# A change to a kernel

A Trainium2 kernel in Tile. Each change is traced through the code before it is run; then its result is given, and at the end why.

## The inputs

From the reference program:

~~~python
D_MODEL = 1024
BATCH = 1
SEQ = 512
DEPTH = 1
GRID_W = 64
CTX_LEN = 256
NA_HEAD_DIM = 64
N_NA_HEADS = (D_MODEL // 2) // NA_HEAD_DIM
NA_WIDTH = N_NA_HEADS * NA_HEAD_DIM
NA_WIN_H = 8
NA_WIN_W = 16
NA_QBLOCK_W = 16
NA_KSPAN_W = NA_QBLOCK_W + NA_WIN_W
ROPE_BASE = 10000.0
HG_DK = 128
HG_DV = 128
N_HG_HEADS = (D_MODEL // 2) // HG_DV
HG_KEY_WIDTH = N_HG_HEADS * HG_DK
HG_WIDTH = N_HG_HEADS * HG_DV
HG_CHUNK = 32
MIX_WIDTH = NA_WIDTH + HG_WIDTH
IN_COLS = 3 * NA_WIDTH + 3 * HG_KEY_WIDTH + 2 * HG_WIDTH
N_EXPERTS = 16
EC_CAPACITY_FACTOR = 2
D_EXPERT = ((8 * D_MODEL // 3 + 63) // 64) * 64
RMS_EPS = 1e-6
kernel_name = 'hybrid_na_hgrn2_ec_diffusion_block'
_drawn_inputs = setup_inputs
def setup_inputs(seed: int = 0) -> dict:
    key = jax.random.key(seed)
    ks = jax.random.split(key, 19)
    nrm = jax.random.normal
    d = D_MODEL
    f32 = jnp.float32
    return {
        'x': nrm(ks[0], (BATCH, SEQ, d), f32),
        'c': nrm(ks[1], (BATCH, d), f32),
        'ctx': nrm(ks[2], (BATCH, CTX_LEN, d), f32),
        'c_ctx': nrm(ks[3], (d,), f32),
        'w_mod': 0.5 * d ** -0.5 * nrm(ks[4], (DEPTH, d, 6 * d), f32),
        'b_mod': 0.01 * nrm(ks[5], (DEPTH, 6 * d), f32),
        'g_pre1': 1.0 + 0.05 * nrm(ks[6], (DEPTH, d), f32),
        'g_post1': 1.0 + 0.05 * nrm(ks[7], (DEPTH, d), f32),
        'g_pre2': 1.0 + 0.05 * nrm(ks[8], (DEPTH, d), f32),
        'g_post2': 1.0 + 0.05 * nrm(ks[9], (DEPTH, d), f32),
        'w_in': d ** -0.5 * nrm(ks[10], (DEPTH, d, IN_COLS), f32),
        'w_out': MIX_WIDTH ** -0.5 * nrm(ks[11], (DEPTH, MIX_WIDTH, d), f32),
        'na_rpb': 0.1 * nrm(ks[12], (DEPTH, N_NA_HEADS, 2 * NA_WIN_H - 1, 2 * NA_WIN_W - 1), f32),
        'hg_lb_logits': 0.5 * nrm(ks[13], (DEPTH + 1, HG_KEY_WIDTH), f32),
        'hg_norm': 1.0 + 0.05 * nrm(ks[14], (DEPTH, HG_DV), f32),
        'w_router': d ** -0.5 * nrm(ks[15], (DEPTH, d, N_EXPERTS), f32),
        'w_gate': d ** -0.5 * nrm(ks[16], (DEPTH, N_EXPERTS, d, D_EXPERT), f32),
        'w_up': d ** -0.5 * nrm(ks[17], (DEPTH, N_EXPERTS, d, D_EXPERT), f32),
        'w_down': D_EXPERT ** -0.5 * nrm(ks[18], (DEPTH, N_EXPERTS, D_EXPERT, d), f32),
    }
def setup_inputs(seed=0):
    import zlib
    import numpy as np
    out = dict(_drawn_inputs(seed))
    spreads = {}
    factors = {'g_post2': 3.807, 'na_rpb': 3.149}
    for name, (base, spread) in spreads.items():
        noise = np.random.default_rng([zlib.crc32(name.encode()), seed]).standard_normal(out[name].shape)
        drawn = base * np.exp(spread * noise) if base else spread * noise
        out[name] = jnp.asarray(drawn.astype(out[name].dtype))
    for name, factor in factors.items():
        out[name] = (out[name] * factor).astype(out[name].dtype)
    return out
~~~

## The kernel

This version passes the check below. Parts that the changes do not touch are left out, as marked.

~~~python
from contextlib import ExitStack
import numpy as np
import concourse.bass as bass
import concourse.tile as tile
from concourse import mybir
from concourse._compat import with_exitstack
F32 = mybir.dt.float32
F32R = mybir.dt.float32r
U32 = mybir.dt.uint32
I32 = mybir.dt.int32
AF = mybir.ActivationFunctionType
OP = mybir.AluOpType
PSUM = bass.MemoryType.PSUM
D = 1024
KT = D // 128
SEQ = 512
CTX = 256
NT = SEQ + CTX
GW = 64
NCB = 4
HG = 4
CH = 32
NE = 16
CAP = 64
DE = 2752
EPS = 1e-6
BIG = 1e30
COLS = {"qn": 0, "kn": 512, "vn": 1024, "qh": 1536, "zf": 2048, "zb": 2560, "ih": 3072, "gh": 3584}
C_ID = 0
C_RC = 128
C_RS = C_RC + 512
C_WIN = C_RS + 512
C_RST = C_WIN + 96
C_MF = C_RST + 512
C_MB = C_MF + 128
C_XF = C_MB + 128
C_XB = C_XF + 192
C_IOTA = C_XB + 192
NCONST = C_IOTA + 64
N_SMALL = 48
def constants():
    c = np.zeros((128, NCONST), np.float32)
    p = np.arange(128)
    c[:, C_ID:C_ID + 128] = np.eye(128, dtype=np.float32)
    t = np.arange(SEQ)
    inv = (np.float32(10000.0) ** (-np.arange(0, 32, 2, dtype=np.float32) / np.float32(32))).astype(np.float32)
    dd = p % 64
    pos = np.where((dd < 32)[:, None], (t // GW)[None, :], (t % GW)[None, :]).astype(np.float32)
    ang = (pos * inv[dd % 16][:, None]).astype(np.float32)
    c[:, C_RC:C_RC + 512] = np.cos(ang)
    sgn = np.where(dd % 32 < 16, -1.0, 1.0).astype(np.float32)
    c[:, C_RS:C_RS + 512] = np.sin(ang) * sgn[:, None]
    qq = p % 16
    for v, (j, c0) in enumerate(((0, 0), (1, 8), (3, 32))):
        q = 16 * j + qq
        w0 = np.clip(q - 8, 0, GW - 16)
        kc = c0 + np.arange(32)
        inw = (kc[None, :] >= w0[:, None]) & (kc[None, :] < w0[:, None] + 16)
        c[:, C_WIN + 32 * v:C_WIN + 32 * v + 32] = np.where(inw, 0.0, BIG)
    c[:, C_RST:C_RST + 512] = (np.arange(512) % CH != 0)[None, :]
    s = p[:, None]
    k = p[None, :]
    same = s // CH == k // CH
    c[:, C_MF:C_MF + 128] = same & (s <= k)
    c[:, C_MB:C_MB + 128] = same & (s >= k)
    sb = (p // CH)[:, None]
    f = [(i, 1) for i in (1, 2, 3)] + [(i, 2) for i in (2, 3)] + [(3, 3)]
    b = [(0, 3)] + [(i, 2) for i in (0, 1)] + [(i, 1) for i in (0, 1, 2)]
    for n, (i, dist) in enumerate(f):
        c[:, C_XF + 32 * n:C_XF + 32 * n + 32] = sb == i - dist
    for n, (i, dist) in enumerate(b):
        c[:, C_XB + 32 * n:C_XB + 32 * n + 32] = sb == i + dist
    c[:, C_IOTA:C_IOTA + 64] = np.arange(64)[None, :]
    return c
def earlier():
    p = np.arange(128)
    r, q = (p // 16)[:, None], p[:, None]
    rt, qt = (p // 16)[None, :], p[None, :]
    m = [rt <= r] * 3 + [qt < q] + [rt < r] * 3
    return np.stack(m, axis=1).astype(np.float32)
def token_order():
    p = np.arange(128)
    return np.concatenate([(p // 16) * GW + 16 * j + p % 16 for j in range(4)])
@with_exitstack
def moe_block(ctx: ExitStack, tc: tile.TileContext, I, out, dbg=None):
    nc = tc.nc
    dbg = dbg or {}
    V, S, G, T = nc.vector, nc.scalar, nc.gpsimd, nc.tensor
    def pool(name, bufs=1, side=None, space=None):
        kw = {"reuse_waits": "tile"}
        if side:
            kw["side"] = side
        if space:
            kw["space"] = space
        cm = tc.tile_pool(name=name, bufs=bufs, **kw)
        return cm, cm.__enter__()
    def close(cm):
        cm.__exit__(None, None, None)
    dram = tc.dram_tile
    NSLOT = 17
    heap_cm, heap = pool("heap", side="left")
    def big(shape, name, dt=F32):
        return heap.tile(list(shape), dt, name=name, tag="h8", bufs=NSLOT)
    ps = ctx.enter_context(tc.tile_pool(name="ps", bufs=1, space=PSUM))
    def pst(shape, tag, bufs):
        return ps.tile(list(shape), F32, name=tag, tag=tag, bufs=bufs)
    def mmt(shape=(128, 512)):
        return pst(shape, "mm", 2)
    def aux(shape=(128, 512)):
        return pst(shape, "aux", 4)
    def otl(shape=(128, 512)):
        return pst(shape, "o", 2)
    side, side2 = [], []
    def tick(n=1, of=side):
        for _ in range(n):
            while of:
                try:
                    next(of[0])
                    break
                except StopIteration:
                    of.pop(0)
    def slot(n=3):
        tick(n)
        tick(1, side2)
    def drain():
        while side2:
            tick(1, side2)
        while side:
            tick()
    cst_cm, cst = pool("cst", side="left")
    cc = cst.tile([128, NCONST], F32, name="cc")
    small = cst.tile([128, N_SMALL], F32, name="small")
    nc.sync.dma_start(small, I["small"])
    nc.sync.dma_start(cc[:, 0:128], I["consts"][:, 0:128])
    ident = cc[:, C_ID:C_ID + 128]
    pm05 = cst.tile([128, 8], F32, name="pm05")
    G.memset(pm05, -0.5)
    sc32 = cst.tile([128, KT, 32], F32, name="sc32")
    G.memset(sc32, 0.0)
    zero1 = cst.tile([128, 1], F32, name="zero1")
    G.memset(zero1, 0.0)
    zero = zero1.to_broadcast([128, 256])
    one1 = cst.tile([128, 1], F32, name="one1")
# ... lines 144 to 147 left out
    onec = cst.tile([128, 2], F32, name="onec")
    G.memset(onec, 0.0)
    G.memset(onec[0:64, 1:2], 1.0)
    thirty = cst.tile([128, 2], F32, name="thirty")
    G.memset(thirty, D ** 0.5)
    G.memset(thirty[64:128, 0:1], 1.0)
    def rnorm_of(ss0, ss1, rs):
        V.tensor_scalar(rs, ss0, ss1, D * EPS, op0=OP.add, op1=OP.add)
        G.tensor_tensor(rs, rs, pm05[:, 0:1], op=OP.pow)
    def rstd_of(ss, rs, n, of=D):
        V.tensor_scalar(rs, ss, 1.0 / of, EPS, op0=OP.mult, op1=OP.add)
        G.tensor_tensor(rs, rs, pm05[:, 0:n], op=OP.pow)
    e_cm, ep = pool("early", side="right")
    xt = []
    def load_x(i):
        if i % 2 == 0:
            load_x.two = big((128, 2, D), f"x{i}")
        x = load_x.two[:, i % 2]
        src = I["x"][i * 128:(i + 1) * 128, :] if i < 4 else I["ctx"][(i - 4) * 128:(i - 3) * 128, :]
        nc.sync.dma_start(x, src)
        xt.append(x)
# ... lines 169 to 177 left out
    def load(u):
        if u < len(ulist):
            name, half = ulist[u]
            c0 = COLS[name] + 256 * half
            raws[u] = big((128, KT, 256), "wraw")
            nc.sync.dma_start(raws[u], I["w_in"][:, c0:c0 + 256].rearrange("(k p) c -> p k c", p=128))
    def split(u):
        if u < len(ulist):
            raw = raws.pop(u)
            hi = big((128, KT, 256), "whi", F32R)
            lo = big((128, KT, 256), "wlo", F32R)
            S.activation(hi, raw, AF.Copy)
            V.tensor_sub(lo, raw, hi.bitcast(F32))
            wparts[u] = hi, lo
    def begin(u):
        split(u + 1)
        load(u + 2)
        return wparts.pop(u)
    load(0)
    sgc = cst.tile([128, 16], F32, name="sgc")
# ... lines 198 to 200 left out
    ss = cst.tile([128, 6], F32, name="ss")
    rs = cst.tile([128, 6], F32, name="rs")
    junk = ep.tile([128, D], F32, name="junk")
    def norm_x(i):
        S.activation(junk, xt[i], AF.Square, accum_out=ss[:, i:i + 1])
        rstd_of(ss[:, i:i + 1], rs[:, i:i + 1], 1)
        V.tensor_scalar(xt[i], xt[i], rs[:, i:i + 1], None, op0=OP.mult)
    def load_half(b):
        wm = []
        for k in range(KT):
            if k % 2 == 0:
                wm2 = big((128, 2, 2, 512), "wm")
            wm.append(wm2[:, k % 2])
            nc.sync.dma_start(wm[k], I["w_mod"][k * 128:(k + 1) * 128, 0:2048].rearrange(
                "p (n c) -> p n c", n=2)[:, :, 512 * b:512 * b + 512])
        return wm
    def mod_half(pm, wm, k):
        for n in range(4):
            T.matmul(pm[32 * n:32 * n + 32, :], sc32[:, k, :], wm[k][:, n // 2, (n % 2) * 256:(n % 2) * 256 + 256],
                     start=(k == 0), stop=(k == KT - 1), tile_position=(0, 32 * n))
# ... lines 221 to 227 left out
    xT = [ep.tile([128, NT], F32, name=f"xT{k}") for k in range(KT)]
    for k in range(KT):
        pl = aux()
        for i in range(4):
            T.transpose(pl[:, i * 128:(i + 1) * 128], xt[i][:, k * 128:(k + 1) * 128], ident)
        S.activation(xT[k][:, 0:512], pl, AF.Copy)
        mod_half(pms[0], wms[0], k)
    for i in range(4, 6):
        load_x(i)
    load(2)
    nc.sync.dma_start(cc[:, 128:], I["consts"][:, 128:])
    modT = cst.tile([128, 2, 16], F32, name="modT")
    hs = cst.tile([128, 2, 8], F32, name="hs")
    def mod_columns(b, pm):
        m1 = ep.tile([128, 256], F32, name=f"m1{b}")
        V.tensor_copy(m1, pm)
        pt = aux((128, 2, 2, 2, 32))
        for q in range(2):
            T.transpose(pt[:, q].rearrange("p v n s -> p (v n s)"), m1[:, q * 128:(q + 1) * 128], ident)
        for s in range(2):
            def at(a):
                return a.rearrange("p (v b n q) -> p b v q n", v=2, b=2, n=2)[:, b]
            for v in range(2):
                V.tensor_add(at(modT[:, s])[:, v], pt[:, :, v, :, s], at(small[:, 24:40])[:, v])
            k = slice(4 * b, 4 * b + 4)
            V.scalar_tensor_tensor(hs[:, s, k], modT[:, s, 8:16][:, k], 1.0, small[:, 16:24][:, k], op0=OP.add, op1=OP.mult)
    hl = [[big((128, 4, 512), f"hl{i}{g}", F32R) for g in range(2)] for i in range(2)]
    hc = [big((128, 8, 256), f"hc{i}", F32R) for i in range(2)]
    def hT(i, k, t0, t1):
        if t0 < 512:
            return hl[i][k // 4][:, k % 4, t0:t1]
        return hc[i][:, k, t0 - 512:t1 - 512]
    def modulated(s, ks, t0, t1):
        for k in ks:
            x = xT[k][:, t0:t1]
            V.tensor_scalar(x, x, hs[:, s, k:k + 1], modT[:, s, k:k + 1], op0=OP.mult, op1=OP.add)
        for k in ks:
            x = xT[k][:, t0:t1]
            S.activation(hT(0, k, t0, t1), x, AF.Copy)
            V.tensor_sub(hT(1, k, t0, t1), x, hT(0, k, t0, t1).bitcast(F32))
    gate = big((128, 4, HG, 128), "gate")
    p2 = [[mmt((128, 2, 256)) for _ in range(2)], [aux((128, 2, 256)) for _ in range(2)]]
    def w2(u):
        return wparts[u]
    def gates(u, k):
        for n, (wx, hx) in enumerate(((0, 0), (1, 0), (0, 1))):
            for t in range(4):
                T.matmul(p2[u][t // 2][:, t % 2], hT(hx, k, t * 128, t * 128 + 128), w2(u)[wx][:, k, :],
                         start=(k == 0 and n == 0 and t % 2 == 0), stop=(k == KT - 1 and n == 2),
                         skip_group_check=True)
# ... lines 278 to 310 left out
    lb = cst.tile([128, HG], F32, name="lb")
    omlb = cst.tile([128, HG], F32, name="omlb")
    lt = cst.tile([128, 4, HG], F32, name="lt")
# ... lines 314 to 321 left out
    def feat(w, f, t0, t1):
        p = mmt((128, t1 - t0))
        a = slice(f * 128, f * 128 + 128)
        n = 0
        for k in range(KT):
            for wx, hx in ((0, 0), (0, 1), (1, 0)):
                T.matmul(p, w[wx][:, k, a], hT(hx, k, t0, t1), start=(n == 0), stop=(n == 3 * KT - 1))
                n += 1
        return p
    def toks(w, t0, p):
        n = 0
        for k in range(KT):
            for wx, hx in ((0, 0), (0, 1), (1, 0)):
                T.matmul(p, hT(hx, k, t0, t0 + 128), w[wx][:, k, :], start=(n == 0), stop=(n == 3 * KT - 1))
                n += 1
# ... lines 337 to 339 left out
    def mod_rest(rows):
        for b in range(2):
            part = big((128, 2048), "part")
            for k in range(KT):
                wm = big((128, 2048), "wm")
                nc.sync.dma_start(wm, I["w_mod"][k * 128:(k + 1) * 128, 2048 * (b + 1):2048 * (b + 2)])
                for c in range(0, 2048, 512):
                    c = slice(c, c + 512)
                    if k == 0:
                        V.tensor_scalar(part[:, c], wm[:, c], sc32[:, k, 0:1], None, op0=OP.mult)
                    else:
                        V.scalar_tensor_tensor(part[:, c], wm[:, c], sc32[:, k, 0:1], part[:, c],
                                               op0=OP.mult, op1=OP.add)
# ... lines 353 to 360 left out
            nc.gpsimd.dma_start(modd[b], r[0:97:32])
    g_cm, gp = pool("hg", side="right")
    hgn = gp.tile([128, 128], F32, name="hgn")
    nc.sync.dma_start(hgn, I["hg_norm"].to_broadcast([128, 128]))
    mixh = big((128, HG, 4, 128), "mixh")
    side2.append(mod_rest(rows))
    rows = None
    def t2k(name, shape=(128, 512)):
        return gp.tile(list(shape), F32, name=name, tag="t2k", bufs=6)
    u = 2
    for half in range(2):
        for t in range(4):
            G.tensor_mul(gate[:, t, 2 * half:2 * half + 2, :], gate[:, t, 2 * half:2 * half + 2, :],
                         hgn[:, None, :].to_broadcast([128, 2, 128]))
    at = []
    for d in range(2):
        a = gp.tile([128, 4, 128], F32, name=f"at{d}")
        G.memset(a, 0.0)
        at.append(a)
    maskf = [cc[:, C_MF:C_MF + 128].bitcast(U32), cc[:, C_MB:C_MB + 128].bitcast(U32)]
    maskx = [cc[:, C_XF:C_XF + 192].bitcast(U32), cc[:, C_XB:C_XB + 192].bitcast(U32)]
    rst = cc[:, C_RST:C_RST + 512]
    def block_order(dst, src):
        return dst.rearrange("p j (r q) -> p r j q", q=16), src.rearrange("p (r j q) -> p r j q", r=8, j=4)
    def chunks(a):
        return a.rearrange("p (n c) -> p n c", c=CH)
    def hgrn_head(h, fks, q, v):
        X = {}
        for d in range(2):
            X[d] = {}
        for d in range(2):
            x, fk = X[d], fks[d]
            x["bb"] = bb = gp.tile([128, NT], F32, name="bb", bufs=2)
# ... lines 394 to 396 left out
            if d:
                bl, bc = bl[:, ::-1], bc[:, ::-1]
            V.tensor_tensor_scan(out=bl, data0=rst, data1=bl, initial=0.0, op0=OP.mult, op1=OP.add)
            V.tensor_tensor_scan(out=bc, data0=one_r, data1=bc, initial=0.0, op0=OP.mult, op1=OP.add)
        yield
        for d in range(2):
            x, bb = X[d], X[d]["bb"]
            x["ee"] = ee = t2k("ee")
            S.activation(ee, bb[:, 0:512], AF.Exp)
            x["kd"] = kd = gp.tile([128, NT], F32, name="kd", bufs=2)
            S.activation(kd[:, 0:512], bb[:, 0:512], AF.Exp, scale=-1.0)
            last = 512 if d else 767
            S.activation(kd[:, 512:768], bb[:, 512:768], AF.Exp, scale=-1.0, bias=bb[:, last:last + 1])
        yield
        for d in range(2):
            x, fk = X[d], fks[d]
            ee, kd = x["ee"], x["kd"]
            x["qx"] = qx = gp.tile([128, 4, 224], F32, name="qx", bufs=2)
# ... lines 415 to 418 left out
            e = gp.tile([128, 4, 4], F32, name="e", bufs=2)
            pre = gp.tile([128, 4, 4], F32, name="pre", bufs=2)
            suf = gp.tile([128, 4, 4], F32, name="suf", bufs=2)
            x["dt"] = dt_ = gp.tile([128, 4], F32, name="dt", bufs=2)
# ... lines 423 to 476 left out
        for d in range(2):
# ... lines 478 to 484 left out
            x["kT"] = kT = gp.tile([128, 5, 128], F32, name="kT", bufs=1)
            S.activation(kT[:, 0:3], pT, AF.Copy)
            S.activation(kT[:, 3:5], pT2, AF.Copy)
            yield
            pS = aux((128, 4, 128))
            T.matmul(pS[:, 3], kT[:, 3], v[:, 4], start=True, stop=False)
            T.matmul(pS[:, 3], kT[:, 4], v[:, 5], start=False, stop=True)
            for n, t in enumerate(order[d][:3]):
                T.matmul(pS[:, n], kT[:, n], v[:, t], start=True, stop=True)
            x["st"] = st = t2k("st", (128, 4, 128))
            V.tensor_copy(st[:, order[d][0]], pS[:, 3])
            for n in range(3):
                a, b = order[d][n], order[d][n + 1]
                V.scalar_tensor_tensor(st[:, b], st[:, a], x["dt"][:, a:a + 1], pS[:, n], op0=OP.mult, op1=OP.add)
            yield
        both = t2k("both", (128, 4, 128))
        V.tensor_add(both, at[0], at[1])
        po = otl((128, 4, 128))
        for t in range(4):
            T.matmul(po[:, t], both[:, t], v[:, t], start=(t == 0), stop=False, skip_group_check=True)
            for d in range(2):
                x = X[d]
                T.matmul(po[:, t], x["qt"][:, t * 128:(t + 1) * 128], x["st"][:, t], start=False, stop=(d == 1),
                         skip_group_check=True)
        yield
        sq = gp.tile([128, 128], F32, name="sq")
        so = gp.tile([128, 4], F32, name="so", bufs=2)
        ro = gp.tile([128, 4], F32, name="ro", bufs=2)
        for t in range(4):
            S.activation(sq, po[:, t], AF.Square, accum_out=so[:, t:t + 1])
        rstd_of(so, ro, 4, 128)
        y = t2k("y", (128, 4, 128))
        for t in range(4):
            V.scalar_tensor_tensor(y[:, t], po[:, t], ro[:, t:t + 1], gate[:, t, h], op0=OP.mult, op1=OP.mult)
        if "hg" in dbg:
            nc.sync.dma_start(dbg["hg"][:, h * 128:(h + 1) * 128].rearrange("(t p) c -> p t c", p=128), y)
        yield
        pY = aux((128, 512))
        for t in range(4):
            T.transpose(pY[:, t * 128:(t + 1) * 128], y[:, t], ident)
        dst, src = block_order(mixh[:, h], pY)
        V.tensor_copy(dst, src)
        yield
    def hgrn_pair(pr, fk, qs, vs):
        S.preload_act_table_set("natural_log_exp_and_others")
        for f in range(2):
            yield from hgrn_head(2 * pr + f, [fk[0][f], fk[1][f]], qs[f], vs[:, :, f * 128:(f + 1) * 128])
    for pr in range(2):
# ... lines 533 to 535 left out
        for f in range(2):
            q = gp.tile([128, 4, 128], F32, name="q", bufs=4)
            p = feat(w, f, 0, 512)
            S.activation(q, p.rearrange("p (t c) -> p t c", t=4), AF.Copy)
            qs.append(q)
            slot()
# ... lines 542 to 544 left out
        for t2 in range(3):
            p = mmt((128, 2, 256))
            for i in range(2):
                toks(w, (2 * t2 + i) * 128, p[:, i])
# ... lines 549 to 551 left out
        for d in range(2):
            w = begin(u)
            u += 1
            for f in range(2):
                k_ = gp.tile([128, NT], F32, name="fk", bufs=4)
                for t0, t1 in ((0, 512), (512, 768)):
                    p = feat(w, f, t0, t1)
                    S.activation(k_[:, t0:t1], p, AF.Sigmoid)
                    if t0:
                        tick(1)
                    else:
                        slot()
                h = 2 * pr + f
                V.tensor_scalar(k_, k_, omlb[:, h:h + 1], lb[:, h:h + 1], op0=OP.mult, op1=OP.add)
                fk[d].append(k_)
        side.append(hgrn_pair(pr, fk, qs, vs))
        qs = vs = fk = None
    rc = cc[:, C_RC:C_RC + 512]
    rsn = cc[:, C_RS:C_RS + 512]
    swap = [(i + 16) % 32 for i in range(32)]
    def rope(src, tile2):
        t1 = tile2("rp1")
        t2 = tile2("rp2")
        V.stream_shuffle(t2, src, mask=swap)
        V.tensor_mul(t1, src, rc)
        G.tensor_mul(t2, t2, rsn)
        return t1, t2
    krot = big((128, 4, 512), "krot")
    kvc = big((128, 2, 4, 256), "kvc")
    kctx = kvc[:, 0]
    vc = kvc[:, 1].rearrange("p a b -> p (a b)").rearrange("p (t f) -> p t f", t=2)
    for half in range(2):
        w = begin(u)
        u += 1
        for f in range(2):
            hp = 2 * half + f
            p = feat(w, f, 0, 512)
            t1, t2 = rope(p, t2k)
            G.tensor_add(krot[:, hp], t1, t2)
            slot()
            p = feat(w, f, 512, 768)
            S.activation(kctx[:, hp], p, AF.Copy)
            tick(1)
    vd = dram([8, 8, 8, 512], F32, name="vd")
# ... lines 596 to 617 left out
    bef = keep.tile([128, 7, 128], F32, name="bef")
    nc.sync.dma_start(bef, I["bef"])
    before = [bef[:, 3 - j:7 - j].rearrange("p b c -> p (b c)") for j in range(4)]
    n_cm, np_ = pool("na", side="right")
# ... lines 622 to 625 left out
    nc.sync.dma_start(vo, vblk[64:448].rearrange("(m p) f -> p m f", p=128))
    def wout(k2):
        raw = big((128, 2, D), "woraw")
        nc.sync.dma_start(raw, I["w_out"][k2 * 256:(k2 + 1) * 256, :].rearrange("(k p) c -> p k c", p=128))
        hi = big((128, 2, D), "wohi", F32R)
        lo = big((128, 2, D), "wolo", F32R)
        S.activation(hi, raw, AF.Copy)
        V.tensor_sub(lo, raw, hi.bitcast(F32))
        return hi, lo
    def outproj(p, lhs, w, n):
        m = 0
        for wx, lx in ((0, 0), (1, 0), (0, 1)):
            for k in range(4):
                T.matmul(p, lhs[lx][:, k], w[k // 2][wx][:, k % 2, n * 512:(n + 1) * 512],
                         start=(m == 0), stop=(m == 11))
                m += 1
    qpl = big((128, 4, 4, 128), "qpl")
    qrot = big((128, 4, 4, 128), "qrot")
    def n2k(name):
        return np_.tile([128, 512], F32, name=name, tag="s", bufs=5)
# ... lines 646 to 660 left out
    rpb = np_.tile([128, 8, 272], F32, name="rpb")
    nc.sync.dma_start(rpb, I["rpb"])
    wr = np_.tile([128, KT, NE], F32, name="wr")
    nc.sync.dma_start(wr, I["w_router"].rearrange("(k p) e -> p k e", p=128))
    mhi = big((128, HG, 4, 128), "mhi", F32R)
    mlo = big((128, HG, 4, 128), "mlo", F32R)
    S.activation(mhi, mixh, AF.Copy)
    V.tensor_sub(mlo, mixh, mhi.bitcast(F32))
    mixh = None
    res2 = [big((128, 2, D), f"res{i}") for i in range(2)]
    res = [res2[j // 2][:, j % 2] for j in range(4)]
    def out_state(mhi, mlo):
        wo = [wout(2), wout(3)]
        for j in range(4):
            for n in range(2):
                p = mmt()
                outproj(p, (mhi[:, :, j], mlo[:, :, j]), wo, n)
                S.activation(res[j][:, n * 512:(n + 1) * 512], p, AF.Copy)
                yield
    side.append(out_state(mhi, mlo))
    mhi = mlo = None
    affs = cst.tile([128, 4, NE], F32, name="affs")
    vt = [[ve[:, 0], ve[:, 1]], [vo[:, 0], vo[:, 1]], [vo[:, 1], vo[:, 2]], [ve[:, 2], ve[:, 3]]]
    pos = {}
    biases = [np_.tile([128, 512], F32, name=f"bias{i}") for i in range(2)]
    for b in biases:
        G.memset(b[:, 256:512], 0.0)
    def att_a(j, h):
        c0 = (0, 8, 24, 32)[j]
        off = (16, 8, 8, 0)[j]
        var = (0, 1, 1, 2)[j]
        win = cc[:, C_WIN + 32 * var:C_WIN + 32 * var + 32]
        hp, pa = h // 2, slice(64 * (h % 2), 64 * (h % 2) + 64)
        bias = biases[h % 2]
        G.tensor_sub(bias[:, 0:256].rearrange("p (b r c) -> p r b c", b=4, r=8),
                     win[:, None, :].to_broadcast([128, 8, 32]).rearrange("p r (b c) -> p r b c", c=8),
                     rpb[:, h, off:off + 256].rearrange("p (r b c) -> p r b c", r=8, b=4))
        p = aux()
        kw = krot[pa, hp].rearrange("p (r b c) -> p b r c", r=8, b=8)[:, c0 // 8:c0 // 8 + 4]
        T.matmul(p[:, 0:256], qrot[pa, hp, j], kw, start=True, stop=True)
        T.matmul(p[:, 256:512], qpl[pa, hp, j], kctx[pa, hp], start=True, stop=True)
        s = n2k("s")
        mn = np_.tile([128, 4], F32, name="mn", bufs=4)
        V.tensor_tensor_reduce(out=s, in0=p, in1=bias, op0=OP.add, op1=OP.min, scale=1.0, scalar=3e38,
                               accum_out=mn[:, 1:2])
        S.activation(s, s, AF.Exp, scale=-1.0, bias=mn[:, 1:2], accum_out=mn[:, 2:3])
        return s, mn
    def att_n(s, mn):
        V.reciprocal(mn[:, 3:4], mn[:, 2:3])
        V.tensor_scalar(s, s, mn[:, 3:4], None, op0=OP.mult)
    def att_b(s):
        pT = aux((128, 4, 128))
        for i in range(4):
            T.transpose(pT[:, i], s[:, i * 128:(i + 1) * 128], ident)
        sT = np_.tile([128, 4, 128], F32, name="sT", bufs=3)
        S.activation(sT, pT, AF.Copy)
        return sT
    def att_c(j, h, sT):
        if h == 0:
            pos[j] = otl((128, 4, 128))
        hp, pa = h // 2, slice(64 * (h % 2), 64 * (h % 2) + 64)
        for i in range(4):
            vv = vt[j][i] if i < 2 else vc[:, i - 2]
            T.matmul(pos[j][pa, hp], vv[:, h * 64:(h + 1) * 64], sT[:, i], start=(i == 0), stop=(i == 3))
    wo_na = []
    gs = [big((128, 2, D), f"gs{i}") for i in range(2)]
    g1, sh2, s2 = gs[0][:, 0], gs[0][:, 1], gs[1][:, 0]
    def gain(t, v):
        src = modd.rearrange("b (v h) c -> (b v) (h c)", v=2)[v:v + 1]
        nc.sync.dma_start(t, src.to_broadcast([128, D]))
    for t, v in ((g1, 0), (sh2, 1), (s2, 2)):
        gain(t, v)
    cr = cst.tile([128, NE], F32, name="cr")
    shT = np_.tile([128, KT, 128], F32, name="hT2", bufs=1)
    def shift_logits():
        for k4 in range(2):
            pT = aux((128, 4, 128))
            for i in range(4):
                T.transpose(pT[:, i], sh2[:, (4 * k4 + i) * 128:(4 * k4 + i + 1) * 128], ident)
            V.tensor_copy(shT[:, 4 * k4:4 * k4 + 4], pT)
        yield
        pr_ = aux((128, NE))
        for k in range(KT):
            T.matmul(pr_, shT[:, k], wr[:, k], start=(k == 0), stop=(k == KT - 1))
        V.tensor_copy(cr, pr_)
        yield
    h22 = [big((128, 2, D), f"h2{i}") for i in range(2)]
    h2 = [h22[j // 2][:, j % 2] for j in range(4)]
    def finish(j):
        po = pos.pop(j)
        nhi = np_.tile([128, 4, 128], F32R, name="nhi", bufs=1)
        nlo = np_.tile([128, 4, 128], F32R, name="nlo", bufs=1)
        S.activation(nhi, po, AF.Copy)
        V.tensor_sub(nlo, po, nhi.bitcast(F32))
        xr = np_.tile([128, D], F32, name="xr", bufs=1)
        nc.gpsimd.dma_start(xr, I["xb"][j * 128:(j + 1) * 128, :])
        if not wo_na:
            wo_na.extend([wout(0), wout(1)])
        yield
        m = np_.tile([128, D], F32, name="m", bufs=1)
        mg = np_.tile([128, D], F32, name="mg", bufs=1)
        sj = np_.tile([128, 8], F32, name="sj", bufs=2)
        junk = np_.tile([128, 512], F32, name="junk2", bufs=1)
        for n in range(2):
            c = slice(n * 512, (n + 1) * 512)
            p = mmt()
            outproj(p, (nhi, nlo), wo_na, n)
            V.tensor_add(m[:, c], p, res[j][:, c])
            S.activation(junk, m[:, c], AF.Square, accum_out=sj[:, n:n + 1])
            V.tensor_mul(mg[:, c], m[:, c], g1[:, c])
            yield
        rnorm_of(sj[:, 0:1], sj[:, 1:2], sj[:, 2:3])
        yield
        x1 = res[j]
        xs2 = h2[j]
        for n in range(2):
            c = slice(n * 512, (n + 1) * 512)
            V.scalar_tensor_tensor(x1[:, c], mg[:, c], sj[:, 2:3], xr[:, c], op0=OP.mult, op1=OP.add)
            S.activation(junk, x1[:, c], AF.Square, accum_out=sj[:, 3 + n:4 + n])
            V.tensor_mul(xs2[:, c], x1[:, c], s2[:, c])
            if n:
                rnorm_of(sj[:, 3:4], sj[:, 4:5], sj[:, 5:6])
            yield
        if "x1" in dbg:
            nc.gpsimd.dma_start(dbg["x1"][j * 128:(j + 1) * 128], x1)
        hT2 = np_.tile([128, KT, 128], F32, name="hT2", bufs=1)
        for k4 in range(2):
            pT = aux((128, 4, 128))
            for i in range(4):
                T.transpose(pT[:, i], xs2[:, (4 * k4 + i) * 128:(4 * k4 + i + 1) * 128], ident)
            S.activation(hT2[:, 4 * k4:4 * k4 + 4], pT, AF.Copy)
            yield
        pr_ = aux((128, NE))
        for k in range(KT):
            T.matmul(pr_, hT2[:, k], wr[:, k], start=(k == 0), stop=(k == KT - 1))
        sm = np_.tile([128, 4], F32, name="sm", bufs=2)
        V.scalar_tensor_tensor(affs[:, j], pr_, sj[:, 5:6], cr, op0=OP.mult, op1=OP.add)
        V.tensor_reduce(sm[:, 1:2], affs[:, j], axis=mybir.AxisListType.X, op=OP.max, negate=True)
        S.activation(affs[:, j], affs[:, j], AF.Exp, bias=sm[:, 1:2], accum_out=sm[:, 2:3])
        V.reciprocal(sm[:, 3:4], sm[:, 2:3])
        V.tensor_scalar(affs[:, j], affs[:, j], sm[:, 3:4], None, op0=OP.mult)
        yield
        for n in range(2):
            c = slice(n * 512, (n + 1) * 512)
            V.scalar_tensor_tensor(xs2[:, c], xs2[:, c], sj[:, 5:6], sh2[:, c], op0=OP.mult, op1=OP.add)
        if "h2" in dbg:
            nc.gpsimd.dma_start(dbg["h2"][j * 128:(j + 1) * 128], xs2)
    side.append(shift_logits())
    def ranks(e, row, rk, rows, c0, c1, part):
        n = c1 - c0
        for j in rows:
            a = affs[:, j, e:e + 1]
            junk = keep.tile([128, 512], F32, name="cmp", bufs=1)
            V.tensor_scalar(junk[:, 0:n], row[:, c0:c1], a, 0.0, op0=OP.is_gt, op1=OP.add,
                            accum_out=rk[:, j, part:part + 1])
            V.scalar_tensor_tensor(junk[:, 0:n], row[:, c0:c1], a, before[j][:, c0:c1], op0=OP.is_equal, op1=OP.mult,
                                   accum_out=rk[:, j, part + 1:part + 2])
    def spread(e, row, j0, j1):
        pr_ = aux((128, (j1 - j0) * 128))
        for j in range(j0, j1):
            T.transpose(pr_[:, (j - j0) * 128:(j - j0 + 1) * 128], affs[:, j, e:e + 1].to_broadcast([128, 128]), ident)
        S.activation(row[:, j0 * 128:j1 * 128], pr_, AF.Copy)
    first = {}
    def ranks_first(part):
        if part == 0:
            first["row"] = keep.tile([128, 512], F32, name="row", bufs=1)
            first["rk"] = keep.tile([128, 4, 4], F32, name="rk4")
            G.memset(first["rk"], 0.0)
            spread(0, first["row"], 0, 3)
        else:
            ranks(0, first["row"], first["rk"], range(3), 0, 384, 0)
        yield
    units = [(j, h) for j in range(4) for h in range(8)]
    A, B = {}, {}
    LB, LC = 2, 3
    for n in range(len(units) + LC):
        if n < len(units):
            A[n] = att_a(*units[n])
        if 0 <= n - 1 < len(units):
            att_n(*A[n - 1])
        if 0 <= n - LB < len(units):
            B[n - LB] = att_b(A.pop(n - LB)[0])
        if n - LC >= 0:
            j, h = units[n - LC]
            att_c(j, h, B.pop(n - LC))
            if h == 7:
                side.append(finish(j))
                if j > 1:
                    side.append(ranks_first(j - 2))
        tick()
    drain()
    if "aff" in dbg:
        nc.gpsimd.dma_start(dbg["aff"].rearrange("(t p) e -> p t e", p=128), affs)
    close(n_cm)
    g1 = sh2 = s2 = gs = None
    ctx.enter_context(tc.manual_schedule())
    m_cm, mp = pool("moe", side="right")
    acc = []
    iota = cc[:, C_IOTA:C_IOTA + CAP]
    def one_hot(hot, rk, i):
        rt = mp.tile([128, 4], F32, name="rt", bufs=2)
        V.tensor_reduce(rt, rk, axis=mybir.AxisListType.X, op=OP.add)
        V.tensor_tensor(hot[:, :, i], iota[:, None, :].to_broadcast([128, 4, CAP]),
                        rt[:, :, None].to_broadcast([128, 4, CAP]), op=OP.is_equal)
    def select(e0, out):
        hot = mp.tile([128, 4, 2, CAP], F32, name="hot", bufs=2)
        xT = mp.tile([128, KT, 2, CAP], F32, name="xT", bufs=2)
        back = mp.tile([128, 512], F32R, name="back", bufs=2)
        gt = mp.tile([128, 2], F32, name="gt", bufs=2)
        out.append((xT, back, gt))
        def gather():
            for k4 in range(2):
                pX = aux((128, 4, 2, CAP))
                for k in range(4):
                    for j in range(4):
                        T.matmul(pX[:, k], h2[j][:, (4 * k4 + k) * 128:(4 * k4 + k + 1) * 128], hot[:, j],
                                 start=(j == 0), stop=(j == 3))
                S.activation(xT[:, 4 * k4:4 * k4 + 4], pX, AF.Copy)
                yield
        def gather_one(i):
# ... lines 881 to 885 left out
            xg = keep.tile([128, 512], F32, name="cmp", bufs=1)
# ... lines 887 to 892 left out
        for i in range(2):
# ... lines 894 to 899 left out
            else:
                row = keep.tile([128, 512], F32, name="row", bufs=1)
                rk = mp.tile([128, 4, 2], F32, name="rk", bufs=2)
# ... lines 903 to 919 left out
        if e0 + 2 == NE:
            hot2 = mp.tile([128, 4, 2, CAP], F32, name="hot", bufs=2)
            for i in range(2):
                G.tensor_copy(hot2[:, :, i], hot[:, :, 1])
            back2 = mp.tile([128, 512], F32R, name="back2")
            gt2 = mp.tile([128, 1], F32, name="gt2")
# ... lines 926 to 932 left out
            for j in range(4):
                T.transpose(pT[:, j * 128:(j + 1) * 128], hot2[:, j].rearrange("p i c -> p (i c)"), ident)
            S.activation(back2, pT, AF.Copy)
    cuts = [(c, min(512, DE - c)) for c in range(0, DE, 512)]
    def expert(e, xT, y, i):
        xe = [xT[:, k, i] for k in range(KT)]
        hid = mp.tile([128, 22, CAP], F32, name="hidT", bufs=1)
        def turn(c, n, sl):
            f0 = c // 128
            pT = aux((128, 4, CAP))
            for f in range((n + 127) // 128):
                m = min(128, n - f * 128)
                T.transpose(pT[0:m, f], sl[:, f * 128:f * 128 + m], ident[0:64, 0:64])
            nf = n // 128
            V.tensor_copy(hid[:, f0:f0 + nf], pT[:, 0:nf])
            if n % 128:
                V.tensor_copy(hid[0:n % 128, f0 + nf], pT[0:n % 128, nf])
        late = None
        for c, n in cuts:
            ws = []
            for nm in ("w_gate", "w_up"):
                src = I[nm][e].rearrange("(k p) f -> p k f", p=128)
                t = []
                for k4 in range(2):
                    w = big((128, 4, 512), nm)
                    nc.sync.dma_start(w[:, :, 0:n], src[:, 4 * k4:4 * k4 + 4, c:c + n])
                    t.append(w)
                ws.append(t)
            p = mmt()
            for k in range(KT):
                for g in range(2):
                    T.matmul(p[64 * g:64 * g + 64, 0:n], xe[k], ws[g][k // 4][:, k % 4, 0:n],
                             start=(k == 0), stop=(k == KT - 1))
            if late:
                turn(*late)
            sl = mp.tile([64, 512], F32, name="sl", bufs=2)
            S.activation(sl[:, 0:n], p[0:64, 0:n], AF.Silu)
            V.tensor_mul(sl[:, 0:n], sl[:, 0:n], p[64:128, 0:n])
            late = c, n, sl
            tick()
        src = I["w_down"][e]
        if e == NE - 1:
            yield from down_last(src, hid, late, turn)
            return
        pd = otl()
        for f0 in range(0, 22, 2):
            w = big((128, 2, D), "w_down")
            if f0 < 20:
                nc.sync.dma_start(w, src[f0 * 128:f0 * 128 + 256].rearrange("(k p) c -> p k c", p=128))
            else:
                nc.sync.dma_start(w[:, 0], src[f0 * 128:f0 * 128 + 128])
                nc.sync.dma_start(w[0:64, 1], src[f0 * 128 + 128:DE])
            for f in range(2):
                m = 64 if f0 + f == 21 else 128
                for g in range(2):
                    T.matmul(pd[64 * g:64 * g + 64], hid[0:m, f0 + f], w[0:m, f, g * 512:(g + 1) * 512],
                             start=(f0 + f == 0), stop=(f0 + f == 21))
            if f0 == 4:
                turn(*late)
            if f0 % 4 == 2:
                tick()
        yield
        for g in range(2):
            S.activation(y[i * CAP:(i + 1) * CAP, g * 512:(g + 1) * 512], pd[64 * g:64 * g + 64], AF.Copy)
    def down_last(src, hid, late, turn):
        for n in range(2):
            pd = otl()
            c = slice(n * 512, n * 512 + 512)
            for f0 in range(0, 22, 4):
                w = big((128, 4, 512), "w_down")
                if f0 < 20:
                    nc.sync.dma_start(w, src[f0 * 128:f0 * 128 + 512, c].rearrange("(k p) c -> p k c", p=128))
                else:
                    nc.sync.dma_start(w[:, 0], src[f0 * 128:f0 * 128 + 128, c])
                    nc.sync.dma_start(w[0:64, 1], src[f0 * 128 + 128:DE, c])
                for f in range(f0, min(f0 + 4, 22)):
                    m, g = 64 if f == 21 else 128, f % 2
                    T.matmul(pd[64 * g:64 * g + 64], hid[0:m, f], w[0:m, f - f0], start=(f < 2), stop=(f >= 20))
                if n == 0 and f0 == 4:
                    turn(*late)
                tick()
            yield pd
    def parts(dst, src, gate_):
        S.activation(dst[0], src, AF.Copy, scale=gate_)
        V.scalar_tensor_tensor(dst[1], src, gate_, dst[0].bitcast(F32), op0=OP.mult, op1=OP.subtract)
    def add_rows(j, n, back, yn):
        p = mmt()
        for i in range(2):
            T.matmul(p, back[:, j * 128:(j + 1) * 128], yn[i], start=(i == 0), stop=(i == 1))
        return acc[j][:, n * 512:(n + 1) * 512], p
    def scatter(e0, back, gt, y, r=slice(0, 2 * CAP)):
        if not acc:
            acc2 = [big((128, 2, D), f"acc{i}") for i in range(2)]
            acc.extend(acc2[j // 2][:, j % 2] for j in range(4))
        yy = mp.tile([128, 2, 2, 512], F32R, name="yy", bufs=1)
        for n in range(2):
            for i in range(2):
                q = slice(i * CAP, (i + 1) * CAP)
                if q.stop <= r.stop:
                    parts([yy[q, 0, n], yy[q, 1, n]], y[q, n * 512:(n + 1) * 512], gt[q, i:i + 1])
        yield
        for j in range(4):
            for n in range(2):
                a, p = add_rows(j, n, back[r], [yy[r, 0, n], yy[r, 1, n]])
                if e0 == 0:
                    V.tensor_copy(a, p)
                else:
                    V.tensor_add(a, a, p)
            yield
    sel = []
    s0 = select(0, sel)
    for _ in range(2):
        next(s0)
    side.append(s0)
    for e0 in range(0, NE, 2):
        xT, back, gt = sel.pop(0)
        y = mp.tile([128, D], F32, name="y", bufs=2)
        for _ in expert(e0, xT, y, 0):
            pass
        drain()
        if e0 + 2 < NE:
            side.append(select(e0 + 2, sel))
            for _ in expert(e0 + 1, xT, y, 1):
                pass
            drain()
            side.append(scatter(e0, back, gt, y))
    side.append(scatter(NE - 2, back, gt, y, slice(0, CAP)))
    xT2, back2, gt2 = sel.pop(0)
    g2 = big((128, 2, D), "g2")[:, 0]
    gain(g2, 3)
    sums = mp.tile([128, 4, 4], F32, name="sums")
    o = big((128, 2, D), "o0"), big((128, 2, D), "o1")
    o = [o[j // 2][:, j % 2] for j in range(4)]
    yl = mp.tile([128, 2, 2, 512], F32R, name="yl")
    for n, pd in enumerate(expert(NE - 1, xT, None, 1)):
        c = slice(n * 512, (n + 1) * 512)
        if n:
            drain()
        parts([yl[:, 0, n], yl[:, 1, n]], pd, gt2)
        def total(j, n):
            a, p = add_rows(j, n, back2, [yl[:, 0, n], yl[:, 1, n]])
            V.tensor_add(a, a, p)
            S.activation(o[j][:, n * 512:(n + 1) * 512], a, AF.Square, accum_out=sums[:, j, n:n + 1])
            if n:
                rnorm_of(sums[:, j, 0:1], sums[:, j, 1:2], sums[:, j, 2:3])
            c = slice(n * 512, (n + 1) * 512)
            G.tensor_mul(a, a, g2[:, c])
        def first():
            for j in range(4):
                total(j, 0)
                yield
        if n == 0:
            side.append(first())
    def close_block(j):
        for n in range(2):
            c = slice(n * 512, (n + 1) * 512)
            V.scalar_tensor_tensor(o[j][:, c], acc[j][:, c], sums[:, j, 2:3], res[j][:, c], op0=OP.mult, op1=OP.add)
        nc.sync.dma_start(out[j * 128:(j + 1) * 128], o[j])
    for j in range(5):
        if j < 4:
# ... lines 1093 to 1121 left out
def kernel(**inputs):
# ... lines 1123 to 1126 left out
    for name, a in layout(**inputs).items():
        a = np.ascontiguousarray(a)
        arrays[f"in_{name}_dram"] = a
        aps[name] = nc.dram_tensor(f"in_{name}_dram", a.shape, mybir.dt.from_np(a.dtype), kind="ExternalInput").ap()
    out = nc.dram_tensor("out_0_dram", (SEQ, D), F32, kind="ExternalOutput").ap()
# ... lines 1132 to 1139 left out
~~~

## The check

Each version is built for the chip and then run in the instruction-level simulator with its race detector on. The run must end, and the outputs must be finite and agree with the reference within bounds. A version can fail by a data race, a semaphore race, a deadlock, NaN or inf, wrong values, a read of memory that it has not written, or a refusal by the build. The simulator fills memory that was never written with NaN and refuses most reads of bytes that still belong to an earlier tile. Tile gives a tile its slot at its first write; tiles of one tag take their slots in the order in which the code first writes them, while other ready work may be reordered; a deadlock over slots is found when the kernel is built.

## Change 1, to the kernel above

~~~diff
--- before.py
+++ after.py
@@ -27,16 +27,15 @@
 BIG = 1e30
 COLS = {"qn": 0, "kn": 512, "vn": 1024, "qh": 1536, "zf": 2048, "zb": 2560, "ih": 3072, "gh": 3584}
 C_ID = 0
-C_RC = 128
+C_IOTA = 128
+C_RC = C_IOTA + 64
 C_RS = C_RC + 512
 C_WIN = C_RS + 512
-C_RST = C_WIN + 96
-C_MF = C_RST + 512
+C_MF = C_WIN + 96
 C_MB = C_MF + 128
 C_XF = C_MB + 128
 C_XB = C_XF + 192
-C_IOTA = C_XB + 192
-NCONST = C_IOTA + 64
+NCONST = C_XB + 192
 N_SMALL = 48
 def constants():
     c = np.zeros((128, NCONST), np.float32)
@@ -57,7 +56,6 @@
         kc = c0 + np.arange(32)
         inw = (kc[None, :] >= w0[:, None]) & (kc[None, :] < w0[:, None] + 16)
         c[:, C_WIN + 32 * v:C_WIN + 32 * v + 32] = np.where(inw, 0.0, BIG)
-    c[:, C_RST:C_RST + 512] = (np.arange(512) % CH != 0)[None, :]
     s = p[:, None]
     k = p[None, :]
     same = s // CH == k // CH
@@ -97,7 +95,7 @@
     def close(cm):
         cm.__exit__(None, None, None)
     dram = tc.dram_tile
-    NSLOT = 17
+    NSLOT = 18
     heap_cm, heap = pool("heap", side="left")
     def big(shape, name, dt=F32):
         return heap.tile(list(shape), dt, name=name, tag="h8", bufs=NSLOT)
@@ -128,10 +126,10 @@
         while side:
             tick()
     cst_cm, cst = pool("cst", side="left")
-    cc = cst.tile([128, NCONST], F32, name="cc")
+    cc = cst.tile([128, C_RC], F32, name="cc")
     small = cst.tile([128, N_SMALL], F32, name="small")
     nc.sync.dma_start(small, I["small"])
-    nc.sync.dma_start(cc[:, 0:128], I["consts"][:, 0:128])
+    nc.sync.dma_start(cc, I["consts"][:, 0:C_RC])
     ident = cc[:, C_ID:C_ID + 128]
     pm05 = cst.tile([128, 8], F32, name="pm05")
     G.memset(pm05, -0.5)
@@ -235,7 +233,10 @@
     for i in range(4, 6):
         load_x(i)
     load(2)
-    nc.sync.dma_start(cc[:, 128:], I["consts"][:, 128:])
+    tab = big((128, NCONST - C_RC), "tab")
+    nc.sync.dma_start(tab, I["consts"][:, C_RC:])
+    def const(c, n):
+        return tab[:, c - C_RC:c - C_RC + n]
     modT = cst.tile([128, 2, 16], F32, name="modT")
     hs = cst.tile([128, 2, 8], F32, name="hs")
     def mod_columns(b, pm):
@@ -377,9 +378,11 @@
         a = gp.tile([128, 4, 128], F32, name=f"at{d}")
         G.memset(a, 0.0)
         at.append(a)
-    maskf = [cc[:, C_MF:C_MF + 128].bitcast(U32), cc[:, C_MB:C_MB + 128].bitcast(U32)]
-    maskx = [cc[:, C_XF:C_XF + 192].bitcast(U32), cc[:, C_XB:C_XB + 192].bitcast(U32)]
-    rst = cc[:, C_RST:C_RST + 512]
+    maskf = [const(C_MF, 128).bitcast(U32), const(C_MB, 128).bitcast(U32)]
+    maskx = [const(C_XF, 192).bitcast(U32), const(C_XB, 192).bitcast(U32)]
+    rst = gp.tile([128, 512], F32, name="rst")
+    G.memset(rst, 1.0)
+    G.memset(rst[:, 0:512:CH], 0.0)
     def block_order(dst, src):
         return dst.rearrange("p j (r q) -> p r j q", q=16), src.rearrange("p (r j q) -> p r j q", r=8, j=4)
     def chunks(a):
@@ -507,13 +510,12 @@
                 T.matmul(po[:, t], x["qt"][:, t * 128:(t + 1) * 128], x["st"][:, t], start=False, stop=(d == 1),
                          skip_group_check=True)
         yield
-        sq = gp.tile([128, 128], F32, name="sq")
+        y = t2k("y", (128, 4, 128))
         so = gp.tile([128, 4], F32, name="so", bufs=2)
         ro = gp.tile([128, 4], F32, name="ro", bufs=2)
         for t in range(4):
-            S.activation(sq, po[:, t], AF.Square, accum_out=so[:, t:t + 1])
+            S.activation(y[:, t], po[:, t], AF.Square, accum_out=so[:, t:t + 1])
         rstd_of(so, ro, 4, 128)
-        y = t2k("y", (128, 4, 128))
         for t in range(4):
             V.scalar_tensor_tensor(y[:, t], po[:, t], ro[:, t:t + 1], gate[:, t, h], op0=OP.mult, op1=OP.mult)
         if "hg" in dbg:
@@ -566,8 +568,8 @@
                 fk[d].append(k_)
         side.append(hgrn_pair(pr, fk, qs, vs))
         qs = vs = fk = None
-    rc = cc[:, C_RC:C_RC + 512]
-    rsn = cc[:, C_RS:C_RS + 512]
+    rc = const(C_RC, 512)
+    rsn = const(C_RS, 512)
     swap = [(i + 16) % 32 for i in range(32)]
     def rope(src, tile2):
         t1 = tile2("rp1")
@@ -689,7 +691,7 @@
         c0 = (0, 8, 24, 32)[j]
         off = (16, 8, 8, 0)[j]
         var = (0, 1, 1, 2)[j]
-        win = cc[:, C_WIN + 32 * var:C_WIN + 32 * var + 32]
+        win = const(C_WIN + 32 * var, 32)
         hp, pa = h // 2, slice(64 * (h % 2), 64 * (h % 2) + 64)
         bias = biases[h % 2]
         G.tensor_sub(bias[:, 0:256].rearrange("p (b r c) -> p r b c", b=4, r=8),
@@ -746,12 +748,25 @@
         yield
     h22 = [big((128, 2, D), f"h2{i}") for i in range(2)]
     h2 = [h22[j // 2][:, j % 2] for j in range(4)]
+    early = {}
+    def project(j, hp):
+        if hp == 0:
+            if not wo_na:
+                wo_na.extend([wout(0), wout(1)])
+            early[j] = ([np_.tile([128, 4, 128], F32R, name=nm, bufs=1) for nm in ("nhi", "nlo")], [mmt(), mmt()])
+        (nhi, nlo), p = early[j]
+        S.activation(nhi[:, hp], pos[j][:, hp], AF.Copy)
+        V.tensor_sub(nlo[:, hp], pos[j][:, hp], nhi[:, hp].bitcast(F32))
+        for n in range(2):
+            for m, (wx, a) in enumerate(((0, nhi), (1, nhi), (0, nlo))):
+                T.matmul(p[n], a[:, hp], wo_na[hp // 2][wx][:, hp % 2, n * 512:(n + 1) * 512],
+                         start=(hp == 0 and m == 0), stop=(hp == 3 and m == 2))
     def finish(j):
-        po = pos.pop(j)
-        nhi = np_.tile([128, 4, 128], F32R, name="nhi", bufs=1)
-        nlo = np_.tile([128, 4, 128], F32R, name="nlo", bufs=1)
-        S.activation(nhi, po, AF.Copy)
-        V.tensor_sub(nlo, po, nhi.bitcast(F32))
+        if j not in early:
+            nhi = np_.tile([128, 4, 128], F32R, name="nhi", bufs=1)
+            nlo = np_.tile([128, 4, 128], F32R, name="nlo", bufs=1)
+            S.activation(nhi, pos[j], AF.Copy)
+            V.tensor_sub(nlo, pos[j], nhi.bitcast(F32))
         xr = np_.tile([128, D], F32, name="xr", bufs=1)
         nc.gpsimd.dma_start(xr, I["xb"][j * 128:(j + 1) * 128, :])
         if not wo_na:
@@ -763,8 +778,11 @@
         junk = np_.tile([128, 512], F32, name="junk2", bufs=1)
         for n in range(2):
             c = slice(n * 512, (n + 1) * 512)
-            p = mmt()
-            outproj(p, (nhi, nlo), wo_na, n)
+            if j in early:
+                p = early[j][1][n]
+            else:
+                p = mmt()
+                outproj(p, (nhi, nlo), wo_na, n)
             V.tensor_add(m[:, c], p, res[j][:, c])
             S.activation(junk, m[:, c], AF.Square, accum_out=sj[:, n:n + 1])
             V.tensor_mul(mg[:, c], m[:, c], g1[:, c])
@@ -843,6 +861,8 @@
         if n - LC >= 0:
             j, h = units[n - LC]
             att_c(j, h, B.pop(n - LC))
+            if j in [3] and h % 2:
+                project(j, h // 2)
             if h == 7:
                 side.append(finish(j))
                 if j > 1:
@@ -852,6 +872,7 @@
     if "aff" in dbg:
         nc.gpsimd.dma_start(dbg["aff"].rearrange("(t p) e -> p t e", p=128), affs)
     close(n_cm)
+    tab = None
     g1 = sh2 = s2 = gs = None
     ctx.enter_context(tc.manual_schedule())
     m_cm, mp = pool("moe", side="right")
@@ -954,7 +975,10 @@
                 src = I[nm][e].rearrange("(k p) f -> p k f", p=128)
                 t = []
                 for k4 in range(2):
-                    w = big((128, 4, 512), nm)
+                    if (c, nm, k4) == (1536, "w_up", 0):
+                        w = mp.tile([128, 4, 512], F32, name="wx", bufs=1)
+                    else:
+                        w = big((128, 4, 512), nm)
                     nc.sync.dma_start(w[:, :, 0:n], src[:, 4 * k4:4 * k4 + 4, c:c + n])
                     t.append(w)
                 ws.append(t)
@@ -1063,7 +1087,7 @@
     sums = mp.tile([128, 4, 4], F32, name="sums")
     o = big((128, 2, D), "o0"), big((128, 2, D), "o1")
     o = [o[j // 2][:, j % 2] for j in range(4)]
-    yl = mp.tile([128, 2, 2, 512], F32R, name="yl")
+    yl = big((128, 2, 2, 512), "yl", F32R)
     for n, pd in enumerate(expert(NE - 1, xT, None, 1)):
         c = slice(n * 512, (n + 1) * 512)
         if n:
~~~

### Trace

1. The diff, hunk by hunk.
 - Constants: C_IOTA=128, C_RC=192, C_RS=704, C_WIN=1216, C_MF=1312, C_MB=1440, C_XF=1568, C_XB=1760, NCONST=1952. C_RST and its table are dropped.
 - NSLOT goes from 17 to 18 for tag "h8".
 - `cc` shrinks to 192 columns and is filled by one DMA.
 - `tab`, 1760 columns, is a new "h8" tile, read through `const`.
 - `maskf`, `maskx`, `rc`, `rsn` and `win` read `tab`. `rst` is a new `gp` tile made by two memsets.
 - `sq` is removed. The squares go into `y` (tag "t2k"), which is allocated earlier.
 - `early` and `project` are new: `nhi`, `nlo` and two "mm" PSUM tiles for j=3, filled per head pair. `finish` uses them when `j in early`.
 - The unit loop calls `project(3, h // 2)` at odd h.
 - `tab = None` after the attention pool closes.
 - `wx` in `mp` (bufs=1) replaces one weight tile per expert. `yl` moves from `mp` to "h8".

2. Is every constant inside its tile? `cc` has columns 0..191: identity 0..127, iota 128..191. `tab` covers 192..1951, and the last view, `const(C_XB, 192)`, is columns 1568..1759 of 1760. At 7040 bytes it fits an 8192-byte slot. The DMA `nc.sync.dma_start(tab, I["consts"][:, C_RC:])` writes all of it before the printed readers. The left-out lines may also index `cc`; nothing is assumed about them.

3. Space. `cst` loses 2272 columns = 9088 bytes and the heap gains 8192. In the hg phase `rst` adds 2048 and `sq` frees 512, a net +640 bytes. In the attention phase the extra "h8" slot is outweighed, net -896, apart from `project`, whose `nhi` and `nlo` carry the same names and bufs as in `finish`. In the moe phase `wx` (8192) replaces `yl` (8192), so the net is again -896. The total cannot be formed, and the growth is small.

4. Is `rst` the old table? `G.memset(rst, 1.0)`, then `G.memset(rst[:, 0:512:CH], 0.0)`, puts zeros at 0, 32, ..., 480, which equals `arange(512) % CH != 0`. Both memsets touch the same tile, so Tile orders them. On GPSIMD each core serves the same 16 partitions in both. The scan reads it afterwards. Values are unchanged.

5. `y` as scratch. `S.activation(y[:, t], po[:, t], AF.Square, ...)` writes SBUF from PSUM, which ScalarE may do. The scalar_tensor_tensor then overwrites `y[:, t]` without reading it, and the write-after-write on one tile is tracked. The "t2k" order stays `both`, then `y`. No t2k release newly depends on the squares, because the old first write of `y` already needed them through `ro`.

6. "h8" slots. `tab` takes one of 18 and leaves 17, as before. In the tail, acc 2, res 2, g2 1, o 2 and yl 1 make 8, leaving 10 for weights. `wx` waits only for the previous expert's matmuls at c=1536, which come earlier in the code. Nothing circular appears here.

7. Now the "mm" tag, `return pst(shape, "mm", 2)`: two slots. When does `project` take them? Units are indexed 8j+h, and att_c handles n-3. Unit 25 is (3,1), so `project(3, 0)` runs at n=28, before that trip's `tick()`. Its loop `for n in range(2)` first-writes both mm tiles with `start=(hp == 0 and m == 0)`. The next calls are project(3,1) at n=30, project(3,2) at n=32 and project(3,3) at n=34. The tiles' reader is in `finish(3)`: `p = early[j][1][n]`, then `V.tensor_add(m[:, c], p, res[j][:, c])`. finish(3) is appended only at n=34. Both slots are thus held until then.

8. Does anyone else need an mm tile in between? Run the side list with no older backlog. out_state yields at n=0..7 and shift_logits at n=8 and 9. finish(0), appended at n=10, has 1+2+1+2+2+1 = 9 yields, n=10..18. finish(1), appended at n=18, runs its tail-to-tail stretch at n=19..27. finish(2), appended at n=26, starts at n=28 after project(3,0). It is not in `early`, so it takes `p = mmt()` at n=29 and again at n=30. Those are the next mm tiles after the two held ones. Older work in `side` would only push them later.

9. Could a shorter queue save it? The earliest finish(2) could start is the tick at n=26, where it is appended. Its first yield would be n=26, outproj 0 at n=27 and outproj 1 at n=28, still after project(3,0) in that same trip. At least one mm tile of finish(2) always follows the two early tiles.

10. Can the early tiles be released first, with finish(2) merely waiting? Their matmuls need pos[3]. Tag "o" has two slots, pos[2] in one and pos[3] in the other, so attention for j=3 can complete, and project(3,3) with it. Release then needs finish(3) to write its `m`. But `m = np_.tile([128, D], F32, name="m", bufs=1)` has one slot, and finish(2)'s `m` comes before finish(3)'s in code order. finish(2)'s `m` is written from its `p`, and it is released only after both halves of `m` are written and read.
 The chain: finish(2) outproj needs an mm slot, which needs finish(3)'s tensor_add to read `early[3]`. That add needs the single slot of `m`, which needs finish(2) to be done with its `m`, which needs finish(2)'s outproj. The cycle is closed. Reordering ready work cannot help, since tiles of one tag are first written in code order.
 In the best case of step 9, finish(2)'s `m` already holds its slot with half written. Its second half needs the blocked mm tile, so the cycle is the same.

11. `nhi` with bufs=1: in step 8's order project's `nhi` is first written at n=28 before finish(2)'s. finish(2) would wait for the project(3,3) matmuls, which can run. That is a delay, not a cycle. `nhi[:, hp]` is complete per pair before its matmuls, since heads 2hp and 2hp+1 are both in pos[3] by odd h. The start and stop flags give one group per bank of 12 matmuls, so the values would be right.

12. Weighing. Constants, `rst`, `y`, `wx` and `yl` hold on the printed lines. The PSUM slot cycle among early[3]'s two mm tiles, finish(2)'s outproj and the one-slot `m` is present on every schedule, and is found when slots are allotted at build. The forecast is a deadlock.

Verdict before the run: it deadlocks (chance of passing: 4 in 100).

### Result

The version deadlocked.

~~~text
DeadlockException: Deadlock detected!
Tile xr_4292 (needed by I-4293, InstDMACopy from kernel.py::771) is waiting for a slot of tag 'xr' (without tag= or offset=, a tile's tag is its name) of pool 'na' (bufs=1); all of that tag's slots are held by xr_4091.
Tile mm_4118 (needed by I-4119, InstMatmult from kernel.py::641) is waiting for a slot of tag 'mm' (without tag= or offset=, a tile's tag is its name) of pool 'ps' (bufs=2); all of that tag's slots are held by mm_4075, mm_4076.
If the tiles on a line above must be live at the same time, raise bufs= for their tag or give some of them another tag.
  line 1156, in kernel: with tile.TileContext(nc) as tc:
~~~

## Trying a fix

Step 10 found it: mm_4075 and mm_4076 are early[3]'s two tiles, and mm_4118 is finish(2)'s `outproj` tile. Tile xr_4292 is finish(3)'s, behind finish(2)'s xr_4091. The early tiles need banks outside "mm"; "aux" has four short-lived slots.

~~~diff
--- before.py
+++ after.py
@@ -754,5 +754,5 @@
             if not wo_na:
                 wo_na.extend([wout(0), wout(1)])
-            early[j] = ([np_.tile([128, 4, 128], F32R, name=nm, bufs=1) for nm in ("nhi", "nlo")], [mmt(), mmt()])
+            early[j] = ([np_.tile([128, 4, 128], F32R, name=nm, bufs=1) for nm in ("nhi", "nlo")], [aux(), aux()])
         (nhi, nlo), p = early[j]
         S.activation(nhi[:, hp], pos[j][:, hp], AF.Copy)
~~~

finish(2) gets both "mm" slots, finishes with `m` and `xr`, and lets finish(3) read and release the early tiles. Two "aux" slots stay for the attention and finish(2) tiles; each is released by its own consumers, none of which waits for early[3]. PSUM stays at eight banks, and SBUF is unchanged. The remaining risk is a fault in the later phase, with `tab`, `wx` or `yl`, hidden by the early stop. Chance of passing: 86 in 100.

The patched version passed the check.

The run confirms that the cycle is gone and that the whole version passes; it was not run on a chip. The patch cures the fault for the check and keeps all of the early projection, giving up two "aux" slots until `finish(3)` reads them. "The early tiles need banks outside "mm"" is too strong: by the code, one of the two could stay there, since `finish(2)` can use the other slot twice. "None of which waits for early[3]" holds for the read of its two PSUM tiles alone: in step 8's order `finish(2)` still waits, through the one slot of `nhi`, for the early matmuls, which can run.

## Why change 1 failed

The deciding rule is that tiles of one tag are first written in code order, within a fixed number of slots; it comes from the check's description. Before the change, each "mm" tile in `finish` was taken just before its `outproj` and read by the `V.tensor_add` that follows. No "mm" tile of a later block was therefore held while `finish(2)` still needed one.

On a chip. The build stops while the instructions are being ordered, so no program exists and nothing reaches a chip.

The trace in hindsight. Steps 7 to 10 decided it, and their counts hold: project calls at n=28, 30, 32 and 34, nine yields per `finish`, `finish(2)`'s tiles at n=29 and 30. Step 10 closed the cycle through `m`, while the message prints `xr`; both have one slot, and for both `finish(3)` waits for `finish(2)`. By the code `m` is the link, since the add that reads the early tiles writes `m` and does not touch `xr`. Step 8 assumed "no older backlog", which rests on left-out lines, but its last sentence covers a backlog and step 9 covers a shorter queue.

The failed build settled the "mm" doubt. The passing patched version shows that the space fits, that step 11's wait on `nhi` is no deadlock in this schedule, and that the outputs, with `rst`, the `y` scratch, `wx` and `yl` as the change has them, are within bounds. It does not check the byte sums of step 3 or the slot count of step 6.

To carry over. When a change first writes tiles of a tag ahead of the code that will read them, count the slots that this leaves, and list every first write of that tag that comes before the read in code order. Where no slot is left for one of them, check whether the read waits, through data or through the slots of any tag, on the work that needs that slot.
